# A change to a kernel

A Trainium2 kernel in raw Bass. Each change is traced through the code before it is run; then its result is given, and at the end why.

## The inputs

From the reference program:

~~~python
D_MODEL = 1024
BATCH = 1
SEQ = 256
DEPTH = 2
N_EVEN = (DEPTH + 1) // 2
N_ODD = DEPTH // 2
EPS = 1e-6
GM_GROUPS = 4
GM_CH = D_MODEL // 8
GM_WIDTH = GM_GROUPS * GM_CH
GM_CHUNK = 128
POOL_WINDOWS = (2, 4, 8, 16)
POOL_GROUPS = len(POOL_WINDOWS)
POOL_CH = D_MODEL // 8
POOL_WIDTH = POOL_GROUPS * POOL_CH
POOL_MAXW = max(POOL_WINDOWS)
EVEN_IN = 2 * GM_WIDTH + POOL_WIDTH
EVEN_MIX = GM_WIDTH + POOL_WIDTH
DA_HEADS = D_MODEL // 128
DA_QK_DIM = 64
DA_V_DIM = 2 * DA_QK_DIM
DA_Q_WIDTH = DA_HEADS * 2 * DA_QK_DIM
DA_V_WIDTH = DA_HEADS * DA_V_DIM
ODD_IN = 2 * DA_Q_WIDTH + DA_V_WIDTH
Q_BLOCK = 128
ROPE_THETA = 10000.0
PEER_HEADS = 8
PEER_NKEYS = 128
PEER_EXPERTS = PEER_NKEYS * PEER_NKEYS
PEER_QDIM = 256
PEER_HALF = PEER_QDIM // 2
PEER_TOPK = 16
PEER_TOKEN_BLOCK = 128
DEPTH_2 = 1
N_MEM = 256
D_MIX = D_MODEL
HEAD_DIM = 64
RET_WIDTH = D_MIX // 2
RWKV_WIDTH = D_MIX - RET_WIDTH
RET_HEADS = RET_WIDTH // HEAD_DIM
RWKV_HEADS = RWKV_WIDTH // HEAD_DIM
def setup_inputs(seed=0):
    out = dict(first_inputs(seed))
    for name, value in second_inputs(seed + 1).items():
        if name != "x":
            out[name + "_2"] = value
    return out
def setup_inputs(seed=0):
    import zlib
    import numpy as np
    out = dict(_drawn_inputs(seed))
    spreads = {}
    factors = {'norm_mix': 3.981,
     'norm_ffn': 3.41,
     'ev_g_v': 8.0,
     'ev_b_s': 7.454,
     'ev_pool_scale': 6.049,
     'od_lam_q1': 8.0,
     'od_g_sub': 7.06,
     'ret_gn_w_2': 2.876,
     'ret_gn_b_2': 7.042,
     'rwkv_w_up_2': 8.0,
     'rwkv_a0_2': 3.865,
     'rwkv_a_up_2': 3.745,
     'rwkv_k_k_2': 3.352,
     'rwkv_k_a_2': 2.755,
     'rwkv_gn_w_2': 3.26,
     'rwkv_gn_b_2': 7.379,
     'norm_xattn_2': 8.0,
     'norm_mem_2': 7.089,
     'norm_mlp_2': 5.928}
    for name, (base, spread) in spreads.items():
        noise = np.random.default_rng([zlib.crc32(name.encode()), seed]).standard_normal(out[name].shape)
        drawn = base * np.exp(spread * noise) if base else spread * noise
        out[name] = __import__('jax').numpy.asarray(drawn.astype(out[name].dtype))
    for name, factor in factors.items():
        out[name] = (out[name] * factor).astype(out[name].dtype)
    return out
~~~

## The kernel

This version passes the check below. Parts that the changes do not touch are left out, as marked.

~~~python
import math
import numpy as np
import concourse.bass as bass
from concourse import mybir
F32 = mybir.dt.float32
F32R = mybir.dt.float32r
I32 = mybir.dt.int32
U32 = mybir.dt.uint32
ALU = mybir.AluOpType
ACT = mybir.ActivationFunctionType
AX_X = mybir.AxisListType.X
P = 128
D = 1024
KB = D // P
T = 256
TT = T // P
BANK = 512
RING = 4
HEADS, TOPK, KEYS = 8, 16, 128
CHUNK = 64
# ... lines 21 to 29 left out
def shape_constants():
# ... lines 31 to 42 left out
    parts = [
# ... lines 44 to 50 left out
    at = 0
    for name, a in parts:
        CONST[name] = (at, at + a.shape[1])
        at += a.shape[1]
    resident = np.concatenate([np.asarray(a, np.float32) for _, a in parts], axis=1)
# ... lines 56 to 75 left out
    before = (s < t) & chunk_same
# ... lines 77 to 87 left out
        self.sem = nc.alloc_semaphore(name)
        self.base = 0
    def at(self, n):
        return n + self.base
    def close(self, raised):
        self.base += raised
# ... lines 94 to 105 left out
class Picks:
    def __init__(self, sb, sums):
        self.top = sb("pick_top", [P, TT, 2, TOPK])
        self.at = sb("pick_at", [P, TT, 2, TOPK], U32)
        self.at_f = sb("pick_at_f", [P, TT, 2, TOPK])
        self.sums = sums
        self.best = sb("pick_best", [P, TT, TOPK])
        self.place = sb("pick_place", [P, TT, TOPK], U32)
        self.digit = sb("pick_digit", [P, 2, TT, TOPK], U32)
        self.digit_f = sb("pick_digit_f", [P, 2, TT, TOPK])
        self.chosen = sb("pick_chosen", [P, 2, TT, HEADS * TOPK])
        self.expo = sb("pick_expo", [P, TT, HEADS, TOPK])
        self.total = sb("pick_total", [P, TT * HEADS])
        self.expert = sb("pick_expert", [P, TOPK])
        self.spot = sb("pick_spot", [P, HEADS, TOPK], U32)
        self.by_pick = sb("by_pick", [P, 2, P])
        self.firsts = sb("pick_firsts", [P, P], F32R)
        self.spread_by = sb("spread_by", [P, 2, P], F32R)
SCORES_AT = 112 * T
MEM_AT = 26880
class Core:
    def __init__(self, nc, dram):
        self.nc, self.dram = nc, dram
        sb = lambda name, shape, dt=F32: nc.alloc_sbuf_tensor(name, shape, dt)
        aligned = lambda: (nc.sbuf_base + 31) // 32 * 32
        def over(name, shape, dt, start):
            return nc.alloc_sbuf_tensor_at(name, shape, dt, offset=start)
        arena_at = aligned()
# ... lines 134 to 141 stand in the diff
        self.mem_high = over("mem_high", [P, KB, T], F32R, arena_at + 4 * MEM_AT)
        self.mem_low = over("mem_low", [P, KB, T], F32R, arena_at + 4 * (MEM_AT + KB * T))
        self.hidden_high = over("hidden_high", [P, 32, T], F32R, arena_at + 4 * 10240)
        self.hidden_low = over("hidden_low", [P, 32, T], F32R, arena_at + 4 * 18432)
        raw_at = aligned()
        self.raw = sb("weight_raw", [P, RING, KB * P])
        self.low = over("weight_low", [P, RING, KB * P], F32R, raw_at)
        high_at = aligned()
        self.high = sb("weight_high", [P, RING, KB * P], F32R)
        self.spare = over("spare", [P, RING, KB * P], F32, high_at)
        self.work = sb("work", [P, 512])
        self.squares = sb("squares", [P, 2, T])
        self.kept = sb("kept", [P, 16 * T])
        self.kv = view(self.kept, 0, 16, T)
        self.later = view(self.kept, 0, 2, D)
        self.mem = view(self.kept, 0, KB, T)
        self.silu = self.kept[:, 2 * D:3 * D]
        self.gates = view(self.kept, 3 * D, RING, P)
        self.table = [nc.dram_tensor(f"gate_table{layer}", (P * P * P, 1), F32, kind="Internal").ap() for layer in range(2)]
        self.const = sb("const", [P, dram["resident"].shape[1]])
        self.cols = sb("cols", [P, dram["cols"].shape[1]])
        self.mod = sb("mod", [P, 2, 48])
        self.gain = sb("gain", [P, 4, KB])
        self.trig = sb("trig", [P, 4, T])
        self.pick = Picks(sb, self.kept[:, 3 * D + RING * P:4 * D].rearrange("p (t a b) -> p t a b", t=TT, a=TOPK))
        self.banks = nc.alloc_psum_tensor("bank", [P, 8 * BANK], F32)
        self.bank = [self.banks[:, i * BANK:(i + 1) * BANK] for i in range(8)]
# ... lines 169 to 171 left out
    def sig(self, name):
        if name not in self.flags:
            self.flags[name] = Signal(self.nc, name)
        return self.flags[name]
# ... lines 176 to 181 left out
    def keep_warm(self, count, bank=7):
# ... lines 183 to 189 left out
        sp.wait_ge(self.sig("tiles_used").sem, n + (seg.first + 1))
# ... lines 191 to 205 left out
    def make_high(self, act, seg, n, slot):
        act.wait_ge(self.sig(f"slot{slot}_loaded").sem, n * (16 // RING) + 16 * (seg.first // RING + 1))
        self.nc.scalar.activation(self.high[:, slot, :], self.raw[:, slot, :], ACT.Identity) \
            .then_inc(self.sig("high_ready").sem, 1)
    def make_low(self, eng, seg, n, slot):
        eng.wait_ge(self.sig("high_ready").sem, n + (seg.first + slot + 1))
        eng.tensor_tensor(self.low[:, slot, :], self.raw[:, slot, :], self.high[:, slot, :].bitcast(F32), ALU.subtract) \
            .then_inc(self.sig(f"low{slot}_ready").sem, 1)
    def wait_turn(self, pe, seg, turn, slot):
        pe.wait_ge(self.sig(f"low{slot}_ready").sem, turn + (seg.first // RING + 1))
    def first_parts(self, eng, kind):
        seg = self.segments[self.next_segment]
        for slot in range(RING - 1):
            if kind == "high":
# ... lines 220 to 222 left out
    def paced(self, eng, seg, per_turn, ahead, make, finish, every=1, prepared=False):
# ... lines 224 to 227 left out
        def turn(i, last):
            for t in range(per_turn):
                if (t + 1) % every == 0:
                    finish(i, t)
                if not (last and t + ahead >= per_turn):
# ... lines 233 to 238 left out
        squared, added = self.sig("squared"), self.sig("squares_added")
# ... lines 240 to 245 left out
        squared, added = self.sig("squared"), self.sig("squares_added")
# ... lines 247 to 253 left out
        squared, added, summed = self.sig("squared"), self.sig("squares_added"), self.sig("square_sums")
# ... lines 255 to 264 left out
        self.nc.scalar.activation(root, self.bank[4][:, 0:T], ACT.Ln, bias=self.c("eps"), scale=1.0 / D).then_inc(logged.sem, 1)
        act.wait_ge(logged.sem, logged.at(1))
        return self.nc.scalar.activation(root, root, ACT.Exp, scale=-0.5)
    def close_root(self):
        for name, n in (("squared", KB), ("squares_added", KB - 2), ("square_sums", 1), ("root_logged", 1)):
            self.sig(name).close(n)
    def square_apart(self, act, parts, src, n, ready=None):
        squared = self.sig("squared")
        if ready is not None:
            act.wait_ge(ready.sem, ready.at(n + 1))
        self.nc.scalar.activation(parts[:, n, :], src[:, n, :], ACT.Square).then_inc(squared.sem, 1)
    def sum_parts(self, pe, parts):
        squared, summed = self.sig("squared"), self.sig("square_sums")
        for n in range(KB):
            pe.wait_ge(squared.sem, squared.at(n + 1))
            mm = self.nc.tensor.matmul(self.bank[4][:, 0:T], self.c("ones"), parts[:, n, :], start=(n == 0), stop=(n == KB - 1))
        mm.then_inc(summed.sem, 1)
    def close_parts_root(self):
        for name, n in (("squared", KB), ("square_sums", 1), ("root_logged", 1)):
            self.sig(name).close(n)
    def product(self, out, slot, rhs, k, start, stop):
        high, low = self.high[:, slot, k * P:(k + 1) * P], self.low[:, slot, k * P:(k + 1) * P]
        skip = not (start or stop)
        mm = None
# ... lines 289 to 294 stand in the diff
        rhs_high, rhs_low = rhs or (self.h_high, self.h_low)
        multiplied, rounded, lowered = sig("norm_scaled"), sig("norm_rounded"), sig("norm_lowered")
        seg, k = self.take_segment()
        following = self.segments[k + 1] if (squares is not None or aside_act is not None) and k + 1 < len(self.segments) else None
        blocks = seg.count // groups
        per_turn = RING * groups
        scaled = view(self.arena, 0, KB, T)
        with nc.Block() as block:
            @block.sync
            def _(sp):
                for dst, name in loads:
                    sp.dma_start(dst, self.dram[name]).then_inc(loaded.sem, 16)
                self.stream(sp, seg, k)
                if loads:
                    sp.wait_ge(loaded.sem, loaded.at(16 * len(loads)))
            @block.tensor
            def _(pe):
                def begin(turn, b, g):
                    slot = (b * groups + g) % RING
                    if g == 0:
                        pe.wait_ge(free.sem, turn * RING + free.at(b + 1 - RING))
                    pe.wait_ge(sig(f"low{slot}_ready").sem,
                               turn * groups + ((b * groups + g) // RING + seg.first // RING + 1))
                    return slot
                def part(b, g, slot, c):
                    x = (rhs_high[:, g * KB + c, :], rhs_low[:, g * KB + c, :])
                    mm = self.product(self.bank[b][:, 0:T], slot, x, c, g + c == 0, g == groups - 1 and c == KB - 1)
# ... lines 322 to 358 left out
            def take_out(eng):
                def finish(i, t):
                    b = t // groups
                    eng.wait_ge(used.sem, i * per_turn + (seg.first + RING + t + 1))
                    take(i * RING + b, self.bank[b][:, 0:T]).then_inc(free.sem, 1)
# ... lines 364 to 372 left out
            def _(act):
# ... lines 374 to 379 left out
                if halves is not None:
                    self.make_high(act, seg, 0, 0)
                    for n in range(KB // 2):
                        if first is not None:
                            act.wait_ge(multiplied.sem, multiplied.at(n + 1))
                        nc.scalar.activation(pair(self.h_high, n), pair(halves, n), ACT.Identity).then_inc(rounded.sem, 1)
                    self.make_high(act, seg, 0, 1)
                    self.make_high(act, seg, 0, 2)
                if norm is not None:
                    shift = norm[2]
                    for c in range(KB):
                        act.wait_ge(multiplied.sem, multiplied.at(c + 1))
                        bias = 0.0 if shift is None else shift[:, c:c + 1]
                        nc.scalar.activation(self.h_high[:, c, :], scaled[:, c, :], ACT.Identity, bias=bias).then_inc(rounded.sem, 1)
                steps = iter(()) if aside_act is None else aside_act(act)
                for n in range(seg.count):
                    last = n + 1 == seg.count
# ... lines 397 to 399 left out
                    if squares is not None and done and last:
                        self.square(act, squares, n // groups, free if squares is self.x else None)
# ... lines 402 to 405 left out
                    if squares is not None and done and not last:
                        self.square(act, squares, n // groups, free if squares is self.x else None)
# ... lines 408 to 411 left out
            def _(dve):
# ... lines 413 to 416 left out
                if halves is not None:
# ... lines 418 to 420 left out
                    for n in range(KB // 2):
# ... lines 422 to 424 left out
                        nc.vector.tensor_tensor(pair(self.h_low, n), pair(halves, n), pair(self.h_high, n).bitcast(F32), ALU.subtract) \
# ... lines 426 to 428 left out
                if norm is not None:
                    src, gain, shift, by = norm
                    def low(c):
                        dve.wait_ge(rounded.sem, rounded.at(c + 1))
                        high = self.h_high[:, c, :].bitcast(F32)
                        if shift is None:
                            i = nc.vector.tensor_tensor(self.h_low[:, c, :], scaled[:, c, :], high, ALU.subtract)
                        else:
                            i = nc.vector.scalar_tensor_tensor(out=self.h_low[:, c, :], in0=scaled[:, c, :], scalar=shift[:, c:c + 1],
                                                               in1=high, op0=ALU.add, op1=ALU.subtract)
                        i.then_inc(lowered.sem, 1)
                    for c in range(KB):
                        nc.vector.scalar_tensor_tensor(out=scaled[:, c, :], in0=src[:, c, :], scalar=gain[:, c:c + 1], in1=by,
                                                       op0=ALU.mult, op1=ALU.mult).then_inc(multiplied.sem, 1)
                        if c >= 1:
                            low(c - 1)
                    low(KB - 1)
# ... lines 446 to 468 left out
        free.close(blocks)
        loaded.close(16 * len(loads))
    def copy_to(self, dst, func=ACT.Identity, offset=0):
# ... lines 472 to 501 left out
def modulations(core, dve, blocks):
    nc, sig = core.nc, core.sig
# ... lines 504 to 506 left out
    def biased(first, last):
        part = mod[:, first:last]
        link(nc.vector.tensor_tensor(part, part, core.col("ada_b")[:, first:last], ALU.add))
# ... lines 510 to 555 left out
class MemoryProjection:
    def __init__(self, core):
        self.core = core
        self.seg, k = core.take_segment()
        self.following = core.segments[k + 1]
        self.used, self.kept = core.sig("tiles_used"), core.sig("memory_kept")
# ... lines 562 to 567 left out
    def high(self, act, *tiles):
        for n in tiles:
            self.core.make_high(act, self.seg, n - n % RING, n % RING)
    def low(self, eng, *tiles):
        for n in tiles:
            self.core.make_low(eng, self.seg, n - n % RING, n % RING)
    def lows(self, eng, *tiles):
        for n in tiles:
            self.low(eng, n)
# ... lines 577 to 579 left out
    def multiply(self, pe, *tiles):
        core = self.core
        for n in tiles:
# ... lines 583 to 585 left out
            for c in range(KB):
                mm = core.product(self.bank(n), n % RING, (core.mem_high[:, c, :], core.mem_low[:, c, :]), c, c == 0, c == KB - 1)
# ... lines 588 to 590 left out
    def keep(self, act, *tiles):
        core = self.core
        for n in tiles:
            act.wait_ge(self.used.sem, self.seg.first + RING + n + 1)
            core.nc.scalar.activation(core.kv[:, n, :], self.bank(n), ACT.Identity).then_inc(self.kept.sem, 1)
def setup(core):
    nc, sig = core.nc, core.sig
    row_loaded, cols_loaded, tables = sig("row_loaded"), sig("cols_loaded"), sig("tables_loaded")
    silu_kept = sig("silu_kept")
    with nc.Block() as block:
# ... lines 601 to 614 left out
        def _(act):
# ... lines 616 to 627 left out
            core.first_parts(act, "high")
# ... lines 629 to 638 left out
            nc.vector.memset(core.scratch[:, 9 * T:9 * T + 1], 0.0).then_inc(sig("bank_free").sem, RING)
            nc.vector.memset(core.scratch[:, 10 * T:10 * T + 1], 0.0).then_inc(sig("tiles_used").sem, RING)
# ... lines 641 to 647 left out
def angle_parts(core):
    A = core.arena
    return (A[:, 8192:8192 + 2 * T].bitcast(I32), view(A, 8704, 2, T), A[:, 9216:9216 + T], view(A, 9472, 4, T))
def angles(core, dve, loads):
# ... lines 652 to 656 left out
    for which, freq in enumerate(("inv_freq_a", "inv_freq_b")):
        for quarter in range(2):
# ... lines 659 to 667 left out
            high = 6.28125
            mid = float(np.float32(np.round((2 * math.pi - high) * 2 ** 20) / 2 ** 20))
            low = 2 * math.pi - high - mid
            for part in (high, mid, low):
# ... lines 672 to 682 left out
        mm = core.nc.tensor.transpose(dst_banks[n // 4][:, (n % 4) * P:(n % 4 + 1) * P], block, core.c("ident"))
        if n % 4 == 3 or n == len(src) - 1:
            mm.then_inc(raised.sem, 1)
def token_major(core, jobs, aside=None):
    nc, sig = core.nc, core.sig
# ... lines 688 to 694 left out
    with nc.Block() as block:
# ... lines 696 to 702 left out
        def _(act):
            for n, (src, dst, t, b) in enumerate(groups):
                act.wait_ge(turned.sem, turned.at(n + 1))
                nc.scalar.activation(dst[:, t, b * P:(b + 4) * P], core.bank[n % 4][:], ACT.Identity).then_inc(kept.sem, 1)
# ... lines 707 to 713 left out
def even_mixer(core):
    nc, sig, A = core.nc, core.sig, core.arena
# ... lines 716 to 728 left out
    wide = [P, 4, T]
    root = core.work[:, 0:T]
    with nc.Block() as block:
# ... lines 732 to 750 left out
        def _(act):
            nc.scalar.activation(v, v, ACT.Gelu).then_inc(gelus.sem, 1)
            nc.scalar.activation(u, u, ACT.Gelu)
# ... lines 754 to 757 left out
        def _(dve):
# ... lines 759 to 762 left out
            link(nc.vector.scalar_tensor_tensor(out=centred, in0=mean.unsqueeze(1).to_broadcast(wide), scalar=-1.0 / 512,
# ... lines 764 to 780 left out
            link(nc.vector.tensor_tensor(centred, centred, root.unsqueeze(1).to_broadcast(wide), ALU.mult))
# ... lines 782 to 786 left out
    token_major(core, [(centred, tokens)], aside=lambda dve: modulations(core, dve, range(30, 34)))
    mixed, pools = sig("spatial_mixed"), sig("pool_mixed")
    with nc.Block() as block:
# ... lines 790 to 811 left out
        def _(act):
            for g in range(4):
                act.wait_ge(pools.sem, pools.at(g + 1))
                nc.scalar.activation(cat[:, 4 + g, :], core.bank[4 + g][:, 0:T], ACT.Identity, scale=core.col("ev_pool_scale", g))
# ... lines 816 to 826 left out
def peer_queries(core, layer):
    nc, sig, A = core.nc, core.sig, core.arena
# ... lines 829 to 837 left out
    with nc.Block() as block:
        @block.tensor
        def _(pe):
            for g in range(TT * 4):
                t, first = g // 4, (g % 4) * 4
                if g >= 4:
                    pe.wait_ge(kept.sem, kept.at(g - 3))
                for q in range(4):
                    mm = nc.tensor.matmul(core.bank[g % 4][:, q * KEYS:(q + 1) * KEYS],
                                          queries[:, first + q, t * P:(t + 1) * P], keys[:, first + q, :],
                                          start=True, stop=True)
                mm.then_inc(scored.sem, 1)
        @block.scalar
        def _(act):
            for g in range(TT * 4):
                act.wait_ge(scored.sem, scored.at(g + 1))
                nc.scalar.activation(core.arena[:, SCORES_AT + g * BANK:SCORES_AT + (g + 1) * BANK], core.bank[g % 4][:], ACT.Identity) \
                    .then_inc(kept.sem, 1)
            core.first_parts(act, "high")
            if turning:
                nc.scalar.activation(core.trig[:], angle_parts(core)[3], ACT.Sin)
        @block.vector
        def _(dve):
            core.first_parts(dve, "lows")
# ... lines 862 to 869 stand in the diff
    nc, b = core.nc, core.pick
    iota = core.c("iota16").unsqueeze(1).to_broadcast([P, 16, 16])
    sums = lambda n: b.sums[:, n].rearrange("p a b -> p (a b)")
    of_head = slice(h * TOPK, (h + 1) * TOPK)
    sets = [(s, scores[:, t, h, s, :], b.top[:, t, s]) for s in range(2)]
    best, place, total = b.best[:, t], b.place[:, t], sums(t)
    digit, digit_f = b.digit[:, :, t], b.digit_f[:, :, t]
    chosen = b.chosen[:, :, t, of_head]
    for s, keys, top in sets:
        i = nc.vector.max(top[:, 0:8], keys)
    link(i)
    yield
    for s, keys, top in sets:
        nc.vector.max_index(b.at[:, t, s, 0:8], top[:, 0:8], keys)
    yield
    for s, keys, top in sets:
        i = nc.vector.match_replace(keys, top[:, 0:8], keys, LOWEST)
    link(i)
    yield
    for s, keys, top in sets:
        i = nc.vector.max(top[:, 8:16], keys)
    link(i)
    yield
# ... lines 893 to 936 left out
    yield
SCATTERED_EARLY = HEADS - 1
def scatter_gates(core, pool, layer, heads):
    b, scattered, gated = core.pick, core.sig("gates_scattered"), core.sig("gates_ready")
    for h in heads:
        pool.wait_ge(gated.sem, gated.at(h + 1))
        if h:
            pool.wait_ge(scattered.sem, scattered.at(16 * TOPK * h))
        for i in range(TOPK):
            pool.indirect_dma_start(core.table[layer], bass.IndirectOffsetOnAxis(ap=b.spot[:, h, i:i + 1], axis=0),
                                    b.expo[:, 0, h, i:i + 1], None, compute_op=ALU.add).then_inc(scattered.sem, 16)
def load_gates(core, sp, layer, n):
    slot = n % RING
    if n >= RING:
        weighed = core.sig("acts_weighed")
        sp.wait_ge(weighed.sem, weighed.at(n - RING + 1))
    sp.dma_start(core.gates[:, slot, :], core.table[layer].rearrange("(f s t) o -> f s (t o)", f=P, t=P)[n]) \
        .then_inc(core.sig(f"gates{slot}_loaded").sem, 16)
def weigh(core, dve, acts, n):
    slot, loaded = n % RING, core.sig(f"gates{n % RING}_loaded")
    dve.wait_ge(loaded.sem, loaded.at(16 * (n // RING + 1)))
    core.nc.vector.tensor_tensor(acts[:, n, 0:P], acts[:, n, 0:P], core.gates[:, slot, :], ALU.mult) \
        .then_inc(core.sig("acts_weighed").sem, 1)
# ... lines 960 to 965 stand in the diff
    acts = view(core.arena, 0, P, T)
    scores = core.arena[:, SCORES_AT:SCORES_AT + 4096].rearrange("p (t h s n) -> p t h s n", t=TT, h=HEADS, s=2)
    b = core.pick
    gates = lambda n: b.expo[:, 0, n, :].unsqueeze(1) if n < HEADS else b.expo[:, 1]
    exp_at = {picked_at(h) + 2: h for h in range(HEADS)} | {PICKED_BY + 2: HEADS}
    gate_at = {picked_at(h) + 4: h for h in range(HEADS)} | {GATED_BY: HEADS}
    with nc.Block() as block:
        @block.sync
        def _(sp):
            if layer == 0:
                sp.wait_ge(cleared.sem, 16 * CLEARINGS)
                for n in range(EARLY_MODS, EARLY_MODS + 2):
                    load_later_modulation(core, sp, n)
            core.stream(sp, seg, k)
        @block.tensor
        def _(pe):
            with pe.Fori(0, P // RING) as turn:
                for slot in range(RING):
# ... lines 984 to 1000 stand in the diff
                else:
                    core.make_high(act, following, 0, ahead - P)
                if ahead in exp_at:
                    h = exp_at[ahead]
                    act.wait_ge(picked.sem, picked.at(h + 1))
# ... lines 1006 to 1011 stand in the diff
            scatter_gates(core, pool, layer, range(SCATTERED_EARLY))
        @block.vector
        def _(dve):
            link = Chain(step, dve)
# ... lines 1016 to 1023 stand in the diff
                    h = gate_at[n]
                    total = b.total[:, 0:1] if h < HEADS else b.total[:, HEADS:2 * HEADS]
                    of = gates(h)
                    dve.wait_ge(exped.sem, exped.at(h + 1))
                    link(nc.vector.tensor_reduce(total, of, AX_X, ALU.add))
                    link(nc.vector.reciprocal(total, total))
                    nc.vector.tensor_tensor(of, of, total.unsqueeze(2).to_broadcast(list(of.shape)), ALU.mult) \
                        .then_inc(gated.sem, 1)
                while done < all_steps and done * PICKED_BY < n * all_steps:
                    next(picking)
                    done += 1
# ... lines 1035 to 1040 stand in the diff
    step.close(step.used)
# ... lines 1042 to 1048 stand in the diff
    seconds, firsts, spread, taken = (sig(n) for n in ("seconds_ready", "firsts_ready", "gates_spread", "gates_taken"))
    differ, distant, ready = sig("differences_ready"), sig("distances_ready"), sig("spread_by_ready")
    acts = view(core.arena, 0, P, T)
    second, gate = b.by_pick[:, 0, :], b.by_pick[:, 1, :]
    groups, ring, size = P // 4, 4, [P, 4, P]
    scattered, gated, cleared = sig("gates_scattered"), sig("gates_ready"), sig("table_cleared")
    hot_first, hot_second = view(core.scratch, 0, 16, P), view(core.scratch, 2048, 16, P)
    group = lambda hot, g: hot[:, 4 * (g % ring):4 * (g % ring) + 4, :]
    gates = lambda g: core.bank[g % ring]
    differences = lambda g: core.bank[ring + g % ring]
    iota, eye, minus_iota = core.c("iota"), b.spread_by[:, 0, :], b.spread_by[:, 1, :]
    with nc.Block() as block:
        @block.gpsimd
        def _(pool):
            scatter_gates(core, pool, layer, range(SCATTERED_EARLY, HEADS))
        @block.sync
        def _(sp):
            sp.wait_ge(scattered.sem, scattered.at(16 * TOPK * HEADS))
            for n in range(RING):
                load_gates(core, sp, layer, n)
        @block.tensor
        def _(pe):
            def difference(g):
                if g == 0:
# ... lines 1073 to 1095 left out
        def _(act):
            nc.scalar.activation(eye, core.c("ident"), ACT.Identity)
            nc.scalar.activation(minus_iota, core.c("minus_iota"), ACT.Identity).then_inc(ready.sem, 1)
# ... lines 1099 to 1113 left out
        def _(dve):
# ... lines 1115 to 1122 left out
            def multiply(g):
                dve.wait_ge(spread.sem, spread.at(g + 2))
                part = acts[:, :, P + 4 * g:P + 4 * g + 8]
# ... lines 1126 to 1134 left out
            for n in range(WEIGHED_EARLY):
                weigh(core, dve, acts, n)
# ... lines 1137 to 1141 left out
def peer_output(core, layer):
    nc, sig = core.nc, core.sig
    used, summed, rounded, split = sig("tiles_used"), sig("experts_summed"), sig("act_rounded"), sig("act_split")
# ... lines 1145 to 1149 left out
    acts = view(core.arena, 0, P, T)
# ... lines 1151 to 1156 left out
        sig(n) for n in ("mem_loaded", "mem_squared", "mem_added", "mem_summed", "mem_logged"))
    mem_total = core.work[:, T:2 * T]
    with nc.Block() as block:
# ... lines 1160 to 1172 left out
        def _(pe):
            products = ((core.act_high, core.high), (core.act_high, core.low), (core.act_low, core.high))
            def tile(turn, slot, first=False, last=False):
                core.wait_turn(pe, seg, turn, slot)
                pe.wait_ge(split.sem, turn * RING + split.at(slot + 1))
                for t in range(TT):
                    of = slice(t * P, (t + 1) * P)
                    for n, (x, w) in enumerate(products):
                        for h in range(2):
                            mm = nc.tensor.matmul(out[2 * t + h][:], x[:, slot, of], w[:, slot, halves[h]], start=(first and n == 0),
                                                  stop=(last and n == 2), skip_group_check=True)
                            if last and n == 2 and (t, h) != (TT - 1, 1):
# ... lines 1185 to 1194 left out
            for slot in range(RING):
                tile(P // RING - 1, slot, last=(slot == RING - 1))
# ... lines 1197 to 1206 left out
        def _(act):
            ahead = RING - 1
            for n in range(P):
# ... lines 1210 to 1213 left out
                nc.scalar.activation(core.act_high[:, n % RING, :], acts[:, n, :], ACT.Identity).then_inc(rounded.sem, 1)
# ... lines 1215 to 1228 left out
            for h in range(2):
                act.wait_ge(summed.sem, summed.at(h + 1))
                nc.scalar.activation(tokens[:, 0, halves[h]], out[h][:], ACT.Identity).then_inc(early.sem, 1)
# ... lines 1232 to 1238 left out
        def _(dve):
            steps = modulations(core, dve, range(EARLY_MODS + LATER // 2, 2 * MODS))
            for n in range(P):
                if n + 1 < P and n + 1 >= WEIGHED_EARLY:
                    weigh(core, dve, acts, n + 1)
                slot = n % RING
                dve.wait_ge(rounded.sem, rounded.at(n + 1))
                nc.vector.tensor_tensor(core.act_low[:, slot, :], acts[:, n, :], core.act_high[:, slot, :].bitcast(F32),
# ... lines 1247 to 1281 left out
    for slot in range(RING):
# ... lines 1283 to 1288 left out
def rope(core, src, dst, pairs, cos, sin, clearing=False, memory=None):
    nc, sig = core.nc, core.sig
# ... lines 1291 to 1295 left out
    with nc.Block() as block:
# ... lines 1297 to 1307 left out
        if memory is not None:
# ... lines 1309 to 1312 left out
            def _(act):
                memory.high(act, 3)
# ... lines 1315 to 1341 left out
def block_rms(core, src, blocks, ones, count, eps, squares, root, centre=None, memory=None, tiles=(), highs=(), lows=()):
    nc, sig = core.nc, core.sig
    step, meaned, squared, summed, logged = (sig(n) for n in ("dve_step", "mean_ready", "squared", "square_sums", "logged"))
# ... lines 1345 to 1347 left out
    with nc.Block() as block:
# ... lines 1349 to 1367 left out
        def _(act):
            core.prepare_root()
            if memory is not None:
                memory.high(act, *highs)
# ... lines 1372 to 1380 left out
        def _(dve):
# ... lines 1382 to 1393 left out
            if memory is not None:
                memory.low(dve, *lows)
# ... lines 1396 to 1399 left out
def odd_mixer(core):
    nc, sig, A = core.nc, core.sig, core.arena
# ... lines 1402 to 1408 left out
    product, gain = A[:, 22164:22164 + 64], A[:, 22228:22229]
# ... lines 1410 to 1413 left out
    with nc.Block() as block:
# ... lines 1415 to 1418 left out
        def _(dve):
            link = Chain(step, dve)
            for i in range(2):
                link(nc.vector.tensor_tensor(product, lam[:, 2 * i], lam[:, 2 * i + 1], ALU.mult))
                link(nc.vector.tensor_reduce(minus_lam[:, i:i + 1], product, AX_X, ALU.add))
# ... lines 1424 to 1442 left out
    with nc.Block() as block:
# ... lines 1444 to 1514 left out
        def _(act):
            for h in range(HEADS + 1):
# ... lines 1517 to 1524 left out
                if h >= 1:
                    act.wait_ge(mixed.sem, mixed.at(h))
                    nc.scalar.activation(o[:, h - 1, :], core.bank[6 + (h - 1) % 2][:, 0:T], ACT.Identity).then_inc(mixed_taken.sem, 1)
                if h < HEADS:
                    act.wait_ge(flipped.sem, flipped.at(h + 1))
                    src, dst = core.bank[4 + h % 2], combined_T[:, h % 2]
                    nc.scalar.activation(dst, src[:, 0:384], ACT.Identity).then_inc(kept.sem, 1)
# ... lines 1532 to 1561 left out
def second_projection(core):
    nc, sig = core.nc, core.sig
# ... lines 1564 to 1574 left out
    def on_scalar(act):
        for c in range(KB):
            yield
            act.wait_ge(multiplied.sem, multiplied.at(c + 1))
            nc.scalar.activation(core.mem_high[:, c, :], scaled[:, c, :], ACT.Identity).then_inc(rounded.sem, 1)
# ... lines 1580 to 1589 left out
def retention(core, memory):
    nc, sig, A = core.nc, core.sig, core.arena
# ... lines 1592 to 1605 left out
    with nc.Block() as block:
# ... lines 1607 to 1620 left out
        def _(pe):
# ... lines 1622 to 1630 left out
            for h in range(8):
# ... lines 1632 to 1636 left out
                nc.tensor.matmul(out[:, 0:T], tokens[:, 0, h * 64:(h + 1) * 64], scores[:, h, 0:T], start=True, stop=False,
                                 skip_group_check=True)
                nc.tensor.matmul(out[:, P:T], tokens[:, 1, h * 64:(h + 1) * 64], scores[:, h, T:3 * P], start=False, stop=True,
                                 skip_group_check=True).then_inc(mixed.sem, 1)
        @block.vector
        def _(dve):
# ... lines 1643 to 1654 left out
            memory.low(dve, 3, 4)
        @block.scalar
        def _(act):
            memory.high(act, 4)
            memory.keep(act, 1, 2)
            memory.high(act, 5)
            for b in range(4):
                act.wait_ge(mixed.sem, mixed.at(2 * b + 2))
                nc.scalar.activation(y[:, b, :], core.bank[4 + b][:, 0:T], ACT.Identity)
# ... lines 1664 to 1672 left out
    with nc.Block() as block:
# ... lines 1674 to 1680 left out
        def _(act):
            nc.scalar.activation(squares, proj[:, 12:16], ACT.Silu).then_inc(gated.sem, 1)
            memory.keep(act, 4)
            memory.high(act, 7)
# ... lines 1685 to 1694 left out
def rwkv(core, memory):
    nc, sig, A = core.nc, core.sig, core.arena
# ... lines 1697 to 1701 left out
    low = proj[:, 28]
# ... lines 1703 to 1706 left out
    with nc.Block() as block:
        @block.scalar
        def _(act):
            nc.scalar.activation(low[0:64], low[0:64], ACT.Tanh)
# ... lines 1711 to 1713 left out
            for b in range(4):
# ... lines 1715 to 1717 left out
                nc.scalar.activation(gate[:, b, :], core.bank[b][:, T:2 * T], ACT.Identity)
                if b == 0:
                    memory.high(act, 8)
# ... lines 1721 to 1724 left out
        def _(pe):
            memory.multiply(pe, 5)
            pe.wait_ge(hidden.sem, hidden.at(1))
            for b in range(4):
# ... lines 1729 to 1731 left out
                nc.tensor.matmul(core.bank[b][:, 0:T], up[0:64, c], low[0:64], start=True, stop=True)
                nc.tensor.matmul(core.bank[4 + b][:, 0:T], up[64:P, c], low[64:P], start=True, stop=True)
# ... lines 1734 to 1737 left out
        def _(dve):
            for b in range(4):
                nc.vector.tensor_scalar(kk[:, b, :], k[:, b, :], core.col("rwkv_k_k_2", b), None, ALU.mult)
            memory.low(dve, 7, 8)
    hidden.close(1)
    sums.close(4)
    squared, summed, bounded, logged, rooted = (sig(x) for x in (
        "squared", "square_sums", "squares_bounded", "logged", "rooted"))
# ... lines 1746 to 1749 left out
    with nc.Block() as block:
# ... lines 1751 to 1755 left out
        def _(dve):
# ... lines 1757 to 1765 left out
            memory.low(dve, 9)
# ... lines 1767 to 1782 left out
        def _(act):
            core.prepare_root()
            memory.high(act, 9)
# ... lines 1786 to 1791 left out
            for n in (6, 7):
                memory.keep(act, n)
                memory.high(act, n + 4)
# ... lines 1795 to 1800 left out
    upto, before, inverse, rest = area(7), area(8), area(9), area(10)
# ... lines 1802 to 1805 left out
    with nc.Block() as block:
# ... lines 1807 to 1813 left out
        def _(dve):
            link = Chain(step, dve)
            link(nc.vector.tensor_tensor(before, decay_sum, decay_log, ALU.subtract))
            last = chunks(decay_sum)[:, :, CHUNK - 1:CHUNK].to_broadcast([P, 16, CHUNK])
            nc.vector.tensor_tensor(chunks(rest), last, chunks(decay_sum), ALU.subtract).then_inc(exped.sem, 1)
            memory.low(dve, 10, 11)
# ... lines 1820 to 1833 left out
        def _(act):
# ... lines 1835 to 1837 left out
            memory.high(act, 12)
            for n in (9, 10, 11):
                memory.keep(act, n)
                memory.high(act, n + 4)
# ... lines 1842 to 1845 left out
    token_major(core, [(a_in, a_tok), (b_end, b_tok), (k_end, k_tok), (v, v_tok)], aside=lambda dve: memory.lows(dve, 12, 13, 14))
    wide = lambda at: view(A, at, 8, P)
    masks = view(core.scratch, 2048, 8, P)
    NT, inv, inv_T = wide(spots[8]), wide(spots[10]), wide(spots[11])
    M1, LT = wide(spots[12]), wide(spots[15])
    RB, RK = wide(spots[16]), wide(spots[17])
    LV, both = view(core.scratch, 0, 8, 64), wide(spots[18])
# ... lines 1853 to 1857 left out
    def tile(t):
# ... lines 1859 to 1918 left out
        with nc.Block() as block:
            @block.tensor
            def _(pe):
# ... lines 1922 to 1937 left out
                for c in range(2):
                    rows = slice(64 * c, 64 * c + 64)
                    for h in range(8):
                        at = slice((h // 2) * 64, (h // 2) * 64 + 64)
                        nc.tensor.matmul(core.bank[3 + c][half(h), at], both[rows, h, 64:P], b_tok[rows, t, hc(h)],
                                         start=True, stop=True, skip_group_check=True)
                    for h in range(8):
                        at = slice(T + (h // 2) * 64, T + (h // 2) * 64 + 64)
                        nc.tensor.matmul(core.bank[3 + c][half(h), at], b_tok[rows, t, hc(h)], both[rows, h, 0:64],
                                         start=True, stop=False, skip_group_check=True)
                        mm = nc.tensor.matmul(core.bank[3 + c][half(h), at], k_tok[rows, t, hc(h)], v_tok[rows, t, hc(h)],
                                              start=False, stop=True, skip_group_check=True)
                    mm.then_inc(full.sem, 1)
                for h in range(8):
                    at = slice((h // 2) * P, (h // 2 + 1) * P)
                    nc.tensor.matmul(core.bank[5][half(h), at], both[:, h, 64:P], RB[:, h, :], start=True, stop=True,
                                     skip_group_check=True)
                    nc.tensor.matmul(core.bank[6][half(h), at], both[:, h, 0:64], RB[:, h, :], start=True, stop=False,
                                     skip_group_check=True)
                    mm = nc.tensor.matmul(core.bank[6][half(h), at], v_tok[:, t, hc(h)], RK[:, h, :], start=False, stop=True,
                                          skip_group_check=True)
# ... lines 1959 to 1984 left out
    with nc.Block() as block:
        @block.tensor
        def _(pe):
            for c in range(1, CHUNKS):
                pe.wait_ge(out_ready.sem, out_ready.at(c))
                if c < CHUNKS - 1:
                    for h in range(8):
                        mm = nc.tensor.matmul(core.bank[c][part(h), (h // 2) * 64:(h // 2) * 64 + 64], M_T_c[part(h), h // 2, c, :],
                                              state(c)[part(h), h // 2, :], start=True, stop=True, skip_group_check=True)
                    mm.then_inc(full.sem, 1)
                for h in range(8):
                    mm = nc.tensor.matmul(core.bank[3 + c][part(h), (h // 2) * 64:(h // 2) * 64 + 64], state(c)[part(h), h // 2, :],
                                          R2[part(h), h // 2, c * CHUNK:(c + 1) * CHUNK], start=True, stop=True, skip_group_check=True)
# ... lines 1998 to 2052 left out
def cross_attention(core):
    nc, sig, A = core.nc, core.sig, core.arena
# ... lines 2055 to 2064 left out
    with nc.Block() as block:
# ... lines 2066 to 2111 left out
        def _(act):
            for h in range(5):
# ... lines 2114 to 2121 left out
                if h >= 1:
                    act.wait_ge(mixed.sem, mixed.at(h))
                    nc.scalar.activation(o[:, 2 * h - 2:2 * h, :], core.bank[4 + (h - 1) % 2][:].rearrange("p (b t) -> p b t", b=2),
                                         ACT.Identity).then_inc(mixed_taken.sem, 1)
                if h < 4:
                    act.wait_ge(flipped.sem, flipped.at(h + 1))
                    s = slice(2 * (h % 2), 2 * (h % 2) + 2)
                    nc.scalar.activation(probs_T[:, s, :], core.bank[2 + h % 2][:].rearrange("p (m t) -> p m t", m=2),
                                         ACT.Identity).then_inc(kept.sem, 1)
# ... lines 2131 to 2134 left out
def mlp(core):
# ... lines 2136 to 2143 left out
    free, rounded = core.sig("bank_free"), core.sig("hidden_rounded")
    def on_scalar(act):
        for n in range(32):
            act.wait_ge(free.sem, free.at(n + 1))
            nc.scalar.activation(core.hidden_high[:, n, :], hidden[:, n, :], ACT.Identity).then_inc(rounded.sem, 1)
# ... lines 2149 to 2170 left out
    def add(name, v):
        v = np.asarray(v).reshape(-1, P).T
        at = COLS_AT[0]
        COLS[name] = (at, at + v.shape[1])
        COLS_AT[0] += v.shape[1]
        names.append(v)
# ... lines 2177 to 2256 left out
    core = Core(nc, dram)
# ... lines 2258 to 2279 left out
~~~

## The check

Each version is built for the chip and then run in the instruction-level simulator with its race detector on. The run must end, and the outputs must be finite and agree with the reference within bounds. A version can fail by a data race, a semaphore race, a deadlock, NaN or inf, wrong values, a read of memory that it has not written, or a refusal by the build. The simulator fills memory that was never written with NaN and refuses most reads of bytes that still belong to an earlier tile.

## Change 1, to the kernel above

~~~diff
--- before.py
+++ after.py
@@ -134,8 +134,8 @@
         self.arena = sb("arena", [P, P * T])
         self.x = sb("x_T", [P, KB, T])
         h_at = aligned()
-        self.h_high = sb("h_high", [P, KB, T], F32R)
-        self.h_low = sb("h_low", [P, KB, T], F32R)
+        self.h_parts = sb("h_parts", [P, KB, 2, T], F32R)
+        self.h_high, self.h_low = self.h_parts[:, :, 0, :], self.h_parts[:, :, 1, :]
         self.scratch = over("scratch", [P, 2 * KB * T], F32, h_at)
         self.act_high = over("act_high", [P, RING, T], F32R, h_at)
         self.act_low = over("act_low", [P, RING, T], F32R, h_at + RING * T * 4)
@@ -289,6 +289,17 @@
         for i, (w, x) in enumerate(((high, rhs[0]), (high, rhs[1]), (low, rhs[0]))):
             mm = self.nc.tensor.matmul(out, w, x, start=(start and i == 0), stop=(stop and i == 2), skip_group_check=skip)
         return mm
+    def side_by_side(self, bank, slot, k):
+        high, low = self.high[:, slot, k * P:(k + 1) * P], self.low[:, slot, k * P:(k + 1) * P]
+        parts, last = self.h_parts[:, k], k == KB - 1
+        wide = lambda: self.nc.tensor.matmul(bank[:], high, parts.rearrange("p s t -> p (s t)"), start=(k == 0), stop=last,
+                                             skip_group_check=True)
+        narrow = lambda: self.nc.tensor.matmul(bank[:, 0:T], low, parts[:, 0, :], start=False, stop=False, skip_group_check=True)
+        if last:
+            narrow()
+            return wide()
+        wide()
+        return narrow()
     def linear(self, engine, take, groups=1, rhs=None, loads=(), aside=None, per_tile=1, norm=None, squares=None, root=None, aside_act=None, halves=None, first=None):
         nc, sig = self.nc, self.sig
         free, used, loaded = sig("bank_free"), sig("tiles_used"), sig("small_loaded")
@@ -862,8 +873,8 @@
     scored.close(8)
     kept.close(8)
 PICK_STEPS = 16
-PICKED_BY = 104
-GATED_BY = 112
+PICKED_BY = 116
+GATED_BY = 122
 def picked_at(h):
     return max(RING - 1, ((h + 1) * PICK_STEPS - 1) * PICKED_BY // (TT * HEADS * PICK_STEPS) + 1)
 def pick_experts(core, link, scores, t, h):
@@ -960,6 +971,7 @@
 def peer_scores(core, layer):
     nc, sig = core.nc, core.sig
     used, free, step, picked = sig("tiles_used"), sig("bank_free"), sig("dve_step"), sig("experts_picked")
+    copied = sig("halves_copied")
     exped, gated, turned, cleared = sig("gates_exped"), sig("gates_ready"), sig("turned"), sig("table_cleared")
     seg, k = core.take_segment()
     following = core.segments[k + 1]
@@ -984,17 +996,21 @@
                     pe.wait_ge(free.sem, turn * RING + free.at(slot + 1 - RING))
                     core.wait_turn(pe, seg, turn, slot)
                     for c in range(KB):
-                        mm = core.product(core.bank[slot][:, 0:T], slot, (core.h_high[:, c, :], core.h_low[:, c, :]), c,
-                                          c == 0, c == KB - 1)
+                        mm = core.side_by_side(core.bank[slot], slot, c)
                     mm.then_inc(used.sem, 1)
             pe.wait_ge(gated.sem, gated.at(HEADS + 1))
             transposes(core, pe, [b.chosen[:, 1, 1, :]], [core.bank[4]], turned)
             transposes(core, pe, [b.expo[:, 1].rearrange("p h k -> p (h k)")], [core.bank[5]], turned)
         @block.scalar
         def _(act):
+            def activate(n):
+                act.wait_ge(free.sem, free.at(n + 1))
+                nc.scalar.activation(acts[:, n, :], acts[:, n, :], ACT.Gelu)
             for n in range(P):
                 act.wait_ge(used.sem, seg.first + RING + n + 1)
-                nc.scalar.activation(acts[:, n, :], core.bank[n % RING][:, 0:T], ACT.Gelu).then_inc(free.sem, 1)
+                nc.scalar.activation(acts[:, n, :], core.bank[n % RING][:, T:2 * T], ACT.Identity).then_inc(copied.sem, 1)
+                if n:
+                    activate(n - 1)
                 ahead = n + RING - 1
                 if ahead < P:
                     core.make_high(act, seg, ahead - ahead % RING, ahead % RING)
@@ -1006,6 +1022,7 @@
                     nc.scalar.activation(gates(h), gates(h), ACT.Exp).then_inc(exped.sem, 1)
                 if layer == 0 and n % RING == RING - 1 and 3 <= n // RING < LATER // 2 + 3:
                     load_later_modulation(core, act, EARLY_MODS + n // RING - 1)
+            activate(P - 1)
         @block.gpsimd
         def _(pool):
             pool.wait_ge(cleared.sem, 16 * CLEARINGS * (layer + 1))
@@ -1016,8 +1033,12 @@
             picking = (i for t in range(TT) for h in range(HEADS) for i in pick_experts(core, link, scores, t, h))
             steps = modulations(core, dve, range(EARLY_MODS, EARLY_MODS + LATER // 2))
             done, all_steps = 0, TT * HEADS * PICK_STEPS
+            def add(n):
+                dve.wait_ge(copied.sem, copied.at(n + 1))
+                nc.vector.tensor_tensor(acts[:, n, :], core.bank[n % RING][:, 0:T], acts[:, n, :], ALU.add).then_inc(free.sem, 1)
             for n in range(RING - 1, P):
                 core.make_low(dve, seg, n - n % RING, n % RING)
+                add(n - RING + 1)
                 if layer == 0 and n >= 10 and n % RING == 2:
                     next(steps, None)
                 if n in gate_at:
@@ -1035,6 +1056,7 @@
             step.used = link.n
             for n in range(RING - 1):
                 core.make_low(dve, following, 0, n)
+                add(P - RING + 1 + n)
             for n in range(2):
                 dve.wait_ge(turned.sem, turned.at(n + 1))
                 nc.vector.tensor_copy(b.by_pick[:, n, :], core.bank[4 + n][:, 0:P])
@@ -1042,7 +1064,7 @@
     turned.close(2)
     picked.close(HEADS + 1)
     exped.close(HEADS + 1)
-    free.close(P)
+    copied.close(P)
 WEIGHED_EARLY = 2
 def peer_weigh(core, layer):
     nc, sig, b = core.nc, core.sig, core.pick
~~~

### Trace

1. The hunks in order.
   - Hunk 1: `h_high` and `h_low` become strided views of one `h_parts` [P, KB, 2, T]. `scratch`, `act_high` and `act_low` still overlay from `h_at`.
   - Hunk 2: new `side_by_side`, with a 512-column and a 256-column matmul per k into one bank.
   - Hunk 3: `PICKED_BY` 104 to 116, `GATED_BY` 112 to 122.
   - Hunk 4: new signal `halves_copied`.
   - Hunk 5: the PE of `peer_scores` calls `side_by_side`. ACT copies columns T..2T into `acts[:, n]`, raises `copied`, then applies Gelu to tile n-1 after a wait on `free`.
   - Hunk 6: a last `activate(P - 1)`.
   - Hunk 7: DVE `add(n)` sums bank half 0 into `acts[:, n]` and raises `free`.
   - Hunk 8: the last three adds.
   - Hunk 9: `free.close(P)` is replaced by `copied.close(P)`.

2. Layout. Do the overlays still fit? Two tensors of KB*T fp32 become one of 2*KB*T, the same 16 KiB per partition, starting at `h_at`. `scratch` has exactly `2 * KB * T` columns. `h_high[:, c, :]` is a unit-step row of T at offset 2*T*c and `h_low[:, c, :]` is T further, so writers and readers that use these names move together. The uses in left-out lines cannot be examined; the printed ones index along dim 1 only.

3. Matmul. `parts.rearrange("p s t -> p (s t)")` is 512 contiguous columns, within the 128x512 moving limit, and the output is 512 fp32, one bank. At k=0, `wide` has start=True, so it clears the bank's bits and writes both halves; `narrow` then adds low*x_high to columns 0..T. At k=7 `narrow` goes first and `wide` ends the group. Half 0 holds high*xh + low*xh and half 1 holds high*xl. Their sum is the three products of `product`. Matmuls complete in program order, so the increment on the last `wide` covers both.

4. Banks. Can ACT and DVE meet in one bank? For tile n, ACT reads bank n%4 after `used`; DVE waits `copied.at(n+1)` before reading that same bank. ACT then goes on to bank (n+1)%4. PE returns to bank n%4 for tile n+4 after `free` counts tile n, which follows both reads. In layer 0 this closes. The add has a single PSUM input, which VectorE allows.

5. Deadlock. ACT trip n blocks in `activate(n - 1)` until DVE's `add(n-1)`, which is in DVE trip n+2 after `make_low(n+2)`. That low needs high n+2, which ACT made in trip n-1 (`ahead` = n+2). So at n=1 DVE trip 3 needs high 3, made in ACT trip 0. At n=60 DVE trip 62 needs high 62, made in ACT trip 59. At the end, `activate(125)` in trip 126 needs the first tail pair, whose following high came in trip 125; `activate(127)` needs the third, whose high came in trip 127 before it. No cycle there.

6. Exp and gates. `picked_at(0)` = 15*116//256+1 = 7: exp at ahead 9 (ACT trip 6), gate at DVE trip 11. ACT trip 6 needs DVE picks by trip 7, and DVE trip 7 needs high 7 from ACT trip 4. For the last pick, all 256 steps end by DVE trip 116, exp is at ahead 118 (ACT trip 115), and the gate is at DVE trip 122. ACT trip 115 also needs `add(114)` in DVE trip 117, whose low 117 needs high 117 from ACT trip 114. This closes.

7. Scores under `acts`. `SCORES_AT = 112 * T` puts token half 0 in tiles 112..119 and half 1 in tiles 120..127. Does the later `PICKED_BY` let ACT overwrite unread scores? Half 0 is picked by trip 58. Half 1 is picked by trip 116. ACT's copy of tile 120 comes after `activate(118)`, hence after `add(118)` in DVE trip 121, after all picks. Copy 112 follows `add(110)` in DVE trip 113. VectorE is strict FIFO, as the Trainium skill's tensor engine page states, and `add` increments after its own completion. The picks are clear of the overlay.

8. The counters at the end of the function. `copied` is raised P times and closed by P, which balances. `free` is raised P times by DVE's `.then_inc(free.sem, 1)`, but the only line in this function that moved its base, `free.close(P)`, is gone. Is it closed elsewhere? The whole end of `peer_scores` is printed: `step`, `turned`, `picked`, `exped`, `copied`. `close` only does `self.base += raised`, and `linear` closes its own `blocks`. The printed signal lists of `peer_weigh` and `peer_output` do not name `bank_free`. The passing kernel accounted for these 128 here, so any other close belongs to other increments.

9. Consequence. After layer 0 the semaphore stands 128 above its base. Every later `free.at(...)` asks for a value already reached long before. `linear`'s bank wait `free.at(b + 1 - RING)` no longer holds PE. When the taking engine also makes the high or low parts, some of that order may survive through `low{slot}_ready`, so that site depends on left-out lines. Other waits have no such stand-in in view: `square(act, squares, ..., free if squares is self.x ...)` and, in `mlp`, `act.wait_ge(free.sem, free.at(n + 1))` before reading `hidden[:, n, :]`.

10. Layer 1 of `peer_scores` decides it on printed lines. Write B for the stale base; at entry the semaphore is already at least B+128. `activate(0)` waits B+1, met at once, and `activate(127)` waits B+128, also met. At ACT trip 1, after copy 1, Gelu reads and writes `acts[:, 0, :]`. DVE's `add(0)` waits only `copied` for tile 0, then reads and writes the same bytes in trip 3. Both follow copy 0, and nothing orders one before the other: `used` for tile 1 depends on its low and on a vacuous `free` wait, and PE does not wait for `add(0)`. The engines are independent without a semaphore, as the Trainium skill's overview says. This is an unordered write pair in SBUF for every tile.

11. Might a semaphore fault or a hang come first? A stale base lowers thresholds, so it cannot create a missing increment; no hang follows. The increments themselves remain one per tile by one engine within the block. The early waits expose data accesses instead.

12. Layer 0 holds, including its score overlay. The lost `free.close(P)` voids every following wait on `bank_free`, first in the odd projections and certainly in layer 1's Gelu against the add. Wrong values would follow from the same accesses, but the race detector meets the unordered accesses first. The forecast is a data race.

Verdict before the run: it fails with a data race (chance of passing: 3 in 100).

### Result

The version failed with a data race.

~~~text
RaceCondition: Single-core race (core 0)
WRITE(x_T) without proper synchronization with prior op READ(x_T) which is Activation instruction #1039, but this WRITE is only synchronized with Activation instructions through #1037.
Prior Instruction I-8946 : ACT Activation wait:S[bank_free]>=65 out=[dt.float32@squares_set:[[512, 128], [1, 256]]] in=[dt.float32@x_T_set:[[2048, 128], [1, 256]], 0, 1, 0] func=ActivationFunctionType.Square  update:S[squared]++1
Current Instruction I-9006 : DVE TensorScalarPtr wait:S[tiles_used]>=321 out=[dt.float32@x_T_set:[[2048, 128], [1, 256]]] in=[dt.float32@bank_set:[[4096, 128], [1, 256]], dt.float32@mod_set+64:[[96, 128], [1, 1]], dt.float32@x_T_set:[[2048, 128], [1, 256]]] op0=AluOpType.mult reverse0=False op1=AluOpType.add reverse1=False apply_transpose=False is_tensor_scalar_addr=False is_scalar_tensor_tensor=True is_tensor_tensor_scan=False negate_second_output=False  update:S[bank_free]++1
~~~

## Trying a fix

Step 9 already found this fault. ACT's `Square` of `x_T` waits `bank_free`>=65, a base of 64 without the 128 of `peer_scores`. It should wait for 193; DVE's `x_T` write behind `tiles_used`>=321 is therefore unordered. The lost `free.close(P)` must return beside `copied.close(P)`.

~~~diff
--- before.py
+++ after.py
@@ -1065,4 +1065,5 @@
     picked.close(HEADS + 1)
     exped.close(HEADS + 1)
+    free.close(P)
     copied.close(P)
 WEIGHED_EARLY = 2
~~~

DVE raises `bank_free` once per tile, 128 in all, and the restored close moves the base by the same count. The square then waits for its own block, and layer 1's Gelu for its own add. No semaphore, space or instruction is added. The remaining risk is a fault after layer 0 that this one hid, such as a left-out use of `scratch` beside the interleaved `h_high` and `h_low`. That risk looks small. Chance of passing: 90 in 100.

The patched version passed the check.

The run confirms that the restored base makes the version pass; it was not run on a chip. The patch cures the fault: the message's wait and layer 1's Gelu regain their thresholds, and it gives up no part of the change. The forecast named left-out uses of `scratch` as a risk, and this run found no fault there. The body of `square` is left out, so the base of 64 is inferred from the message, which reads the first row of `x_T` behind a wait for 65.

## Why change 1 failed

The rule is in the `Signal` lines: `at` returns `n + self.base`, and only `close` moves that base, so the count raised must be closed before a later `at` on that semaphore that starts its count over is meant to wait for new increments. Before the change `free.close(P)` did this for the 128 increments. A chip would be harmed: the Trainium skill's architecture overview says that engines synchronize only through semaphores, and a `Square` that does not wait for the update can sum the old residual. That is not run.

The trace in hindsight. The forecast was right. Step 8 decided it: the increments of `free` stay at 128 while its base no longer moves. Step 9 named the `square(...)` wait that the message reports, and step 12 expected the first effect "in the odd projections".

The results settle the doubt in step 8 about a close elsewhere: the printed wait is the stale value, and the patched version passes with the close restored. Step 10's pair in layer 1, Gelu against `add`, was not reached in the failing run, since the simulator stopped earlier. In the patched version the restored base orders it. Steps 2 and 9 partly rested on left-out lines, and the call sites of `linear` were never seen.

To carry over. When a change touches the increments of a counted semaphore or its closing line, check that its base is still advanced by the count raised before the next waits that start their count over and are meant to count new increments. A stale base here made later waits on that semaphore too weak rather than too strong.
